# A change to a kernel

A Trainium2 kernel in Tile. Each change is traced through the code before it is run; then its result is given, and at the end why.

## The inputs

From the reference program:

~~~python
D_MODEL = 1024
BATCH = 1
SEQ = 512
DEPTH = 2
DEC_BATCH = 8
DEC_SEQ = 8
PAST_LEN = 4096
PAGE_SIZE = 128
N_AB = (DEPTH + 1) // 2
N_C = DEPTH // 2
RMS_EPS = 1e-6
LN_EPS = 1e-5
RET_HEADS = 4
RET_DK = 128
RET_DV = 128
RET_WIDTH = RET_HEADS * RET_DV
RET_CHUNK = 128
ROPE_BASE = 10000.0
GM_GROUPS = 4
GM_GROUP_DIM = 128
GM_WIDTH = GM_GROUPS * GM_GROUP_DIM
GM_CHUNK = 128
AB_SPLITS = [RET_HEADS * RET_DK, 2 * RET_HEADS * RET_DK, 2 * RET_HEADS * RET_DK + RET_WIDTH,
             2 * RET_HEADS * RET_DK + 2 * RET_WIDTH, 2 * RET_HEADS * RET_DK + 2 * RET_WIDTH + GM_WIDTH]
AB_IN = 2 * RET_HEADS * RET_DK + 2 * RET_WIDTH + 2 * GM_WIDTH
AB_OUT = RET_WIDTH + GM_WIDTH
SWA_HEADS = 16
SWA_KV_HEADS = 2
SWA_HD = 64
SWA_GROUP = SWA_HEADS // SWA_KV_HEADS
WINDOW = 128
SWA_SPLITS = [SWA_HEADS * SWA_HD, (SWA_HEADS + SWA_KV_HEADS) * SWA_HD]
SWA_IN = (SWA_HEADS + 2 * SWA_KV_HEADS) * SWA_HD
SWA_OUT = SWA_HEADS * SWA_HD
D_FF = 4 * D_MODEL
def setup_inputs(seed: int = 0) -> dict:
    key = jax.random.key(seed)
    ks = jax.random.split(key, 24)
    f32 = jnp.float32
    nrm = lambda k, shape, scale: jax.random.normal(k, shape, f32) * scale
    return {
        "x_prompt": nrm(ks[0], (BATCH, SEQ, D_MODEL), 1.0),
        "x_sample": nrm(ks[1], (DEC_BATCH, DEC_SEQ, D_MODEL), 1.0),
        "state_ret": nrm(ks[2], (N_AB, DEC_BATCH, RET_HEADS, RET_DK, RET_DV), 1.0),
        "cache_swa_k": nrm(ks[3], (N_C, DEC_BATCH, WINDOW, SWA_KV_HEADS, SWA_HD), 1.0),
        "cache_swa_v": nrm(ks[4], (N_C, DEC_BATCH, WINDOW, SWA_KV_HEADS, SWA_HD), 1.0),
        "norm_mix": 1.0 + nrm(ks[5], (DEPTH, D_MODEL), 0.05),
        "norm_mlp": 1.0 + nrm(ks[6], (DEPTH, D_MODEL), 0.05),
        "norm_final": 1.0 + nrm(ks[7], (D_MODEL,), 0.05),
        "ab_w_in": nrm(ks[8], (N_AB, D_MODEL, AB_IN), D_MODEL ** -0.5),
        "ab_w_s": nrm(ks[9], (N_AB, GM_GROUPS, GM_CHUNK, GM_CHUNK), GM_CHUNK ** -0.5),
        "ab_b_s": 1.0 + nrm(ks[10], (N_AB, GM_GROUPS, GM_CHUNK), 0.1),
        "ab_ln_g": 1.0 + nrm(ks[11], (N_AB, GM_GROUPS, GM_GROUP_DIM), 0.05),
        "ab_ln_b": nrm(ks[12], (N_AB, GM_GROUPS, GM_GROUP_DIM), 0.05),
        "ab_w_o": nrm(ks[13], (N_AB, AB_OUT, D_MODEL), AB_OUT ** -0.5),
        "swa_w_qkv": nrm(ks[14], (N_C, D_MODEL, SWA_IN), D_MODEL ** -0.5),
        "swa_b_qkv": nrm(ks[15], (N_C, SWA_IN), 0.02),
        "swa_sinks": nrm(ks[16], (N_C, SWA_HEADS), 0.5),
        "swa_w_o": nrm(ks[17], (N_C, SWA_OUT, D_MODEL), SWA_OUT ** -0.5),
        "swa_b_o": nrm(ks[18], (N_C, D_MODEL), 0.02),
        "mlp_w_up": nrm(ks[19], (DEPTH, D_MODEL, D_FF), D_MODEL ** -0.5),
        "mlp_w_down": nrm(ks[20], (DEPTH, D_FF, D_MODEL), D_FF ** -0.5),
    }
def setup_inputs(seed=0):
    import zlib
    import numpy as np
    out = dict(_drawn_inputs(seed))
    spreads = {}
    factors = {'swa_sinks': 8.0, 'swa_b_o': 4.74}
    for name, (base, spread) in spreads.items():
        noise = np.random.default_rng([zlib.crc32(name.encode()), seed]).standard_normal(out[name].shape)
        drawn = base * np.exp(spread * noise) if base else spread * noise
        out[name] = __import__('jax').numpy.asarray(drawn.astype(out[name].dtype))
    for name, factor in factors.items():
        out[name] = (out[name] * factor).astype(out[name].dtype)
    return out
~~~

## The kernel

This version passes the check below. Parts that the changes do not touch are left out, as marked.

~~~python
from contextlib import ExitStack
import numpy as np
import concourse.bacc as bacc
import concourse.bass as bass
import concourse.tile as tile
from concourse import mybir
from concourse.bass_utils import run_bass_kernel_spmd
from concourse._compat import with_exitstack
F32 = mybir.dt.float32
F32R = mybir.dt.float32r
AF = mybir.ActivationFunctionType
ALU = mybir.AluOpType
AX = mybir.AxisListType
PSUM = bass.MemoryType.PSUM
P = 128
D = 1024
KC = D // P
NP = 512
NS = 64
T = NP + NS
TH = T // 2
NB = NP // P
DB = 8
DL = 8
NH = 4
W = 128
FB = 8
PAST = 4096
SCALE_R = 128 ** -0.5
SCALE_S = 64 ** -0.5
RMS_EPS = 1e-6
LN_EPS = 1e-5
MINF = -1e30
NW = 21
NW1 = 26
NSB = 4
NK = 9
NW_ = 6
LATE = 5
LOG_G = np.log1p(-np.exp2(-5.0 - np.arange(NH, dtype=np.float32))).astype(np.float32)
def pow_g(h, e):
    return np.exp(LOG_G[h] * np.asarray(e, np.float32)).astype(np.float32)
def consts0():
    out, where = [], {}
    def put(name, a):
        a = np.asarray(a, np.float32)
        full = np.zeros((P, a.shape[1]), np.float32)
        full[: a.shape[0]] = a
        where[name] = (sum(x.shape[1] for x in out), a.shape[1])
        out.append(full)
    inv = (10000.0 ** (-np.arange(64, dtype=np.float64) / 64)).astype(np.float32)
    pos = np.concatenate([np.arange(NP), np.tile(PAST + np.arange(DL), DB)]).astype(np.float32)
# ... lines 53 to 60 left out
    row = [np.concatenate([pow_g(h, i + 1), np.tile(pow_g(h, np.arange(DL) + 1.0), DB)]) * sc for h in range(NH)]
# ... lines 62 to 66 left out
    same = (t[None, :] // DL == t[:, None] // DL) & (ds >= 0)
# ... lines 68 to 74 left out
def consts1():
# ... lines 76 to 85 left out
    for name, a in (("band", band), ("cache", cache), ("new", new)):
        where[name] = (off, a.shape[1])
        off += a.shape[1]
        parts.append(np.where(a, 0.0, MINF).astype(np.float32))
    return np.concatenate(parts, axis=1), where
C0, C0W, ROT = consts0()
C1, C1W = consts1()
COL = {"mix0": 0, "mlp0": 8, "mix1": 16, "mlp1": 24, "fin": 32, "b_o": 40, "b_qkv": 48, "sink_s": 58}
NCOL = 59
UNIT = ("P1", "P5", "P6", "P2", "P7", "P3", "P4")
SUMS = {"P1": "s1", "P5": "s2", "P2": "s3", "P6": "s4"}
FIRST_UNIT = ("P1", "P2", "P3", "P5", "P6", "P4", "P7")
@with_exitstack
def hybrid_step(ctx: ExitStack, tc: tile.TileContext, a, o):
    nc = tc.nc
    keep = ctx.enter_context(tc.tile_pool(name="keep", bufs=1))
    wp = ctx.enter_context(tc.tile_pool(name="wp", bufs=3))
    ps = ctx.enter_context(tc.tile_pool(name="ps", bufs=2, space=PSUM))
    def halves(ap):
        return ap.rearrange("p (a b) -> p a b", a=2)
    def half(hf):
        return slice(hf * TH, (hf + 1) * TH)
    def acc_tile():
        return ps.tile([P, 2, 512], F32, name="acc", tag="acc", bufs=2)
    def m_tile(name="m"):
        return ps.tile([P, 512], F32, name=name, tag="m", bufs=4)
    def ks(name, dt=F32):
        return keep.tile([P, T], dt, name=name, tag="ks", bufs=NK)
    eps_r = keep.tile([P, 1], F32, name="eps_r")
    nc.gpsimd.memset(eps_r, RMS_EPS)
    gfin = keep.tile([P, KC], F32, name="gfin")
    warm = keep.tile([P, 1], F32, name="warm")
    nc.scalar.activation(out=warm, in_=eps_r, func=AF.Abs_reciprocal_sqrt)
    cols = keep.tile([P, NCOL], F32, name="cols")
    nc.scalar.dma_start(out=cols, in_=a["cols"])
    bq8 = keep.tile([P, KC], F32, name="bq8")
    nc.gpsimd.tensor_scalar(out=bq8, in0=cols[:, COL["b_qkv"]:COL["b_qkv"] + KC], scalar1=SCALE_S, scalar2=None,
                            op0=ALU.mult)
    nc.gpsimd.tensor_scalar(out=gfin, in0=cols[:, COL["fin"]:COL["fin"] + KC], scalar1=-0.5, scalar2=None,
                            op0=ALU.mult)
    h, first = [], []
    for c in range(KC):
        t = keep.tile([P, T], F32, name=f"h{c}")
        nc.sync.dma_start(out=t, in_=a["xT"][c])
        h.append(t)
        if c % 2 == 0:
            raw = wp.tile([P, 512], F32, name="rawf", tag="raw", bufs=3)
            nc.sync.dma_start(out=raw, in_=a["w_first"][c // 2])
            first.append(raw)
    idle = ks("idle")
    nc.vector.memset(idle, 0.0)
    cold = m_tile("cold")
    for _ in range(9):
        nc.tensor.matmul(cold[:, 0:P], lhsT=idle[:, 0:P], rhs=idle[:, 0:P], start=True, stop=True)
    ident = keep.tile([P, P], F32, name="ident")
# ... lines 141 to 143 left out
    ones_d = keep.tile([P, P], F32, name="ones_d")
    nc.gpsimd.memset(ones_d, 1.0 / D)
    ones_dr = keep.tile([P, P], F32R, name="ones_dr")
    nc.gpsimd.tensor_copy(out=ones_dr, in_=ones_d)
    w_in, w_qkv = a["w_in"], a["w_qkv"]
    Q, K, V, G, U, GV = ([w_in[4 * j + i] for i in range(4)] for j in range(6))
    order = [V[1], Q[0], K[1], Q[1], V[2], K[2], Q[2], V[3], K[3], Q[3], *GV, *G, *U]
    jobs = [(("left", "right")[j], i) for i in range(len(order)) for j in range(2)]
    spare = []
    def add_pieces(aps):
        for ap in aps:
            jobs.extend([("left", len(order)), ("right", len(order))])
            order.append(ap)
    def add_unit(pair, first):
        jobs.extend((n, len(order)) for n in (FIRST_UNIT if first else UNIT))
        order.extend(pair)
    def add_units(w):
        for m in range(KC // 2):
            add_unit([w[m, i] for i in range(2)], m == 0)
            if m % 2:
                spare.append(len(order) - 1)
    def mlp_order(l, last):
        up, dn = a[f"w_up{l}"], a[f"w_dn{l}"]
        for r in range(32 // FB):
            add_pieces([up[r * FB + f] for f in range(FB)])
            for m in range(KC // 2):
                if last and r == 32 // FB - 1 and m == KC // 2 - 1:
                    add_pieces([dn[r, m, i] for i in range(2)])
                    continue
                add_unit([dn[r, m, i] for i in range(2)], m == 0)
                if m % 2:
                    spare.append(len(order) - 1)
    add_units(a["w_o0"])
    mlp_order(0, False)
    add_pieces([w_qkv[j] for j in (8, 9, 0, 1, 2, 3, 4, 5, 6, 7)])
    add_pieces([a["w_o1"][c] for c in range(KC)])
    mlp_order(1, True)
    raws, parts, owed, spare_open = [], [], [], [False]
    used, done, summed = [0], [0], [0]
    sums, sum_pool = {}, [None]
    def split_into(src, hi, lo, eng=None):
        nc.scalar.copy(out=hi, in_=src)
        (eng or nc.vector).tensor_tensor(out=lo, in0=src, in1=hi.bitcast(F32), op=ALU.subtract)
    def load_to(n):
        while len(raws) < min(n, len(order)):
            if len(raws) in spare:
                raw = sum_pool[0].tile([P, 1024], F32, name="raw", tag="q", bufs=1)
            else:
                raw = wp.tile([P, 1024], F32, name="raw", tag="raw", bufs=3)
            nc.sync.dma_start(out=raw, in_=order[len(raws)].rearrange("p k c -> p (k c)"))
            raws.append(raw)
    def load_free():
        while len(raws) < len(order):
            n = len(raws)
            if n in spare:
                free = spare_open[0] and all(i < done[0] for i in spare if i < n)
            else:
                same = [i for i in range(n) if i not in spare]
                free = len(same) < 3 or same[-3] < done[0]
            if not free:
                break
            load_to(n + 1)
    def blocks_of(i):
        load_to(i + 2)
        return {"a11": raws[i][:, 0:512], "a12": raws[i][:, 512:1024],
                "a21": raws[i + 1][:, 0:512], "a22": raws[i + 1][:, 512:1024]}
    def total(k, i):
        if (k, i) not in sums:
            b = blocks_of(i)
            x, y = {"s1": ("a21", "a22"), "s2": ("s1", "a11"), "s3": ("a21", "a11"), "s4": ("s2", "a12")}[k]
            x = b[x] if x in b else total(x, i)
            sums[k, i] = sum_pool[0].tile([P, 512], F32, name=k, tag="sum", bufs=4)
            nc.vector.tensor_tensor(out=sums[k, i], in0=x, in1=b[y], op=ALU.add)
        return sums[k, i]
    SOURCE = {"P1": "a11", "P2": "a12", "P4": "a22", "P5": "s1", "P6": "s2", "P7": "s3", "P3": "s4"}
    def prepare():
        n, i = jobs[len(parts)]
        if n in ("left", "right"):
            load_to(i + 1)
            src = raws[i][:, 0:512] if n == "left" else raws[i][:, 512:1024]
        else:
            src = blocks_of(i).get(SOURCE[n])
            src = total(SOURCE[n], i) if src is None else src
        hi, lo = (wp.tile([P, 512], F32R, name=t, tag=t, bufs=NW_) for t in ("whi", "wlo"))
        nc.scalar.copy(out=hi, in_=src)
        owed.append((src, hi, lo, n, i))
        parts.append((hi, lo))
    def split_high(n):
        while len(parts) < min(n, len(jobs)):
            prepare()
    def split_low(n=1):
        for _ in range(min(n, len(owed))):
            src, hi, lo, n_, i = owed.pop(0)
            nc.vector.tensor_tensor(out=lo, in0=src, in1=hi.bitcast(F32), op=ALU.subtract)
            if n_ == "P2":
                total("s4", i)
                total("s3", i)
            if n_ in ("right", "P2", "P4"):
                done[0] = i + (2 if n_ == "P4" else 1)
    def split_to(n):
        while len(parts) < min(n, len(jobs)):
            prepare()
            split_low(len(owed))
    def ahead_to(n):
        n = min(n, len(jobs))
        while len(parts) < n or owed:
            while summed[0] < min(len(parts) + 2, len(jobs)):
                job, i = jobs[summed[0]]
                k = SUMS.get(job)
                if k:
                    total(k, i)
                summed[0] += 1
            if len(parts) < n:
                prepare()
            split_low()
        load_free()
    def take(n):
        i = used[0]
        used[0] += n
        split_to(i + n)
        return parts[i:i + n]
    def pieces(n, ahead=1):
        i = used[0]
        split_to(i + 2 * n + 2 * ahead)
        load_to(done[0] + 2)
        return take(2 * n)
    def block(outs, w, x, sides, start, stop):
        for si, (w_, x_) in enumerate(((w[0], x[0]), (w[0], x[1]), (w[1], x[0]))):
            for hf, out in zip(sides, outs):
                nc.tensor.matmul(out, lhsT=w_, rhs=x_[:, hf if isinstance(hf, slice) else half(hf)],
                                 start=(start and si == 0), stop=(stop and si == 2))
    def product(out, w, x, ks_, start, stop, by_block=False):
        pairs = ((0, 0), (0, 1), (1, 0))
        if by_block:
            steps = [(k, s) for k in ks_ for s in ((0, 0), (1, 0), (0, 1))]
        else:
            steps = [(k, s) for s in pairs for k in ks_]
        for n, (k, (wi, xi)) in enumerate(steps):
            nc.tensor.matmul(out, lhsT=w[wi][:, k * P:(k + 1) * P], rhs=x(k)[xi], start=(start and n == 0),
                             stop=(stop and n == len(steps) - 1), skip_group_check=True)
    def cut(piece, k):
        return [w[:, (k % 4) * P:(k % 4 + 1) * P] for w in piece[k // 4]]
    def gemm(xs, outs=None, sides=(0, 1), mid=None, ahead=1):
        n = len(xs)
        view = None
        if outs is None:
            acc = acc_tile()
            outs, view = [acc[:, hf, 0:TH] for hf in range(2)], acc[:, :, 0:TH]
        got = pieces(n // 8, ahead)
        for k in range(n):
            for fn in (mid or {}).get(k, ()):
                fn()
            block(outs, cut(got, k), xs[k], sides, k == 0, k == n - 1)
        return view
    slot = [0]
    due = {}
    def later(d, fn):
        due.setdefault(slot[0] + d, []).append(fn)
    def stages():
        for fn in due.pop(slot[0], []):
            fn()
        slot[0] += 1
    def drain():
        while due:
            stages()
    def chunk(xs, evac):
        evac(gemm(xs))
        stages()
    def newton(x, r0, out):
        nc.vector.tensor_tensor(out=x, in0=x, in1=r0, op=ALU.mult)
        nc.vector.tensor_scalar(out=x, in0=x, scalar1=-0.5, scalar2=1.5, op0=ALU.mult, op1=ALU.add)
        nc.vector.tensor_tensor(out=out, in0=x, in1=r0, op=ALU.mult)
    def two_parts(sq, temp):
        hi, lo = temp("sqh", F32R), temp("sql", F32R)
        split_into(sq, hi, lo)
        return hi, lo
    def mean_rsqrt(ones_r, sq, out, temp, parts_=None):
        hi, lo = parts_ or two_parts(sq, temp)
        r0, x = temp("rs0"), temp("rsx")
        for hf in range(2):
            ms = m_tile("ms")
            nc.tensor.matmul(ms[:, 0:TH], lhsT=ones_r, rhs=hi[:, half(hf)], start=True, stop=False)
            nc.tensor.matmul(ms[:, 0:TH], lhsT=ones_r, rhs=lo[:, half(hf)], start=False, stop=True)
            nc.scalar.activation(out=r0[:, half(hf)], in_=ms[:, 0:TH], func=AF.Abs_reciprocal_sqrt, bias=eps_r)
            nc.vector.scalar_tensor_tensor(out=x[:, half(hf)], in0=ms[:, 0:TH], scalar=RMS_EPS, in1=r0[:, half(hf)],
                                           op0=ALU.add, op1=ALU.mult)
        newton(x, r0, out)
    class Norm:
        def __init__(self, gcol):
            self.gcol, self.xs, self.ssq = gcol, [], None
        def chunk(self, c, eng=None):
            self.operands(c)
            self.square(c, eng=eng)
        def operands(self, c):
            g = cols[:, self.gcol + c:self.gcol + c + 1]
            hi = keep.tile([P, T], F32R, name="xhi", tag="xhi", bufs=KC)
            lo = keep.tile([P, T], F32R, name="xlo", tag="xlo", bufs=KC)
            nc.scalar.activation(out=hi, in_=h[c], func=AF.Copy, scale=g)
            nc.vector.scalar_tensor_tensor(out=lo, in0=h[c], scalar=g, in1=hi.bitcast(F32),
                                           op0=ALU.mult, op1=ALU.subtract)
            self.xs.append((hi, lo))
        def square(self, c, pool=False, add=True, eng=None):
            sq = ks("ssq" if c == 0 else "sq")
            if pool:
                nc.gpsimd.tensor_tensor(out=sq, in0=h[c], in1=h[c], op=ALU.mult)
            else:
                nc.scalar.activation(out=sq, in_=h[c], func=AF.Square)
            if not add:
                return sq
            if c == 0:
                self.ssq = sq
            else:
                (eng or nc.gpsimd).tensor_tensor(out=self.ssq, in0=self.ssq, in1=sq, op=ALU.add)
        def finish(self, parts_=None):
            self.rstd = ks("rstd")
            mean_rsqrt(ones_dr, self.ssq, self.rstd, ks, parts_)
            self.rv = halves(self.rstd)
    def add_residual(dc, view, bias=None):
        hv = halves(h[dc])
        if bias is None:
            nc.vector.tensor_tensor(out=hv, in0=view, in1=hv, op=ALU.add)
        else:
            nc.vector.scalar_tensor_tensor(out=hv, in0=view, scalar=bias, in1=hv, op0=ALU.add, op1=ALU.add)
    def mlp(norm, nxt):
        with tc.tile_pool(name="mlp", bufs=2) as mp:
            sum_pool[0] = mp
            with tc.manual_schedule(engines={mybir.EngineType.DVE, mybir.EngineType.Activation}):
                left = rounds_of(norm, nxt, mp)
            if nxt is None:
                last_unit(*left)
    class Closing(Norm):
        def operands(self, c):
            pass
    def rounds_of(norm, nxt, mp):
        rounds, closing = 32 // FB, Closing(COL["fin"])
        def up():
            acc, got = acc_tile(), take(2)
            for k in range(KC):
                block([acc[:, hf, 0:TH] for hf in range(2)], cut(got, k), norm.xs[k], (0, 1), k == 0, k == KC - 1)
            ahead_to(used[0] + NW_ - 2)
            return acc[:, :, 0:TH]
        def flat(v):
            return v.rearrange("p a b -> p (a b)")
        for r in range(rounds):
            acts, firsts = [], []
            for p in range(FB // 2):
                q = mp.tile([P, 8, TH], F32, name="q", tag="q", bufs=1)
                hi = mp.tile([P, 7, TH], F32R, name="ahi", tag="ahi", bufs=FB // 2)
                lo = mp.tile([P, 7, TH], F32R, name="alo", tag="alo", bufs=FB // 2)
                for j in range(2):
                    view = up()
                    if r == 0 and p == 0 and j == 0:
                        norm.finish()
                    t = mp.tile([P, T], F32, name="t", tag="t")
                    nc.vector.scalar_tensor_tensor(out=halves(t), in0=view, scalar=0.0, in1=norm.rv,
                                                   op0=ALU.max, op1=ALU.mult)
                    if p == FB // 2 - 1 and j == 1:
                        ahead_to(used[0] + NW_ - 1)
                    seg = slice(2 * j, 2 * j + 2)
                    nc.scalar.activation(out=flat(q[:, seg]), in_=t, func=AF.Square)
                def two(s0, s1):
                    nc.scalar.copy(out=hi[:, s0 - 1:s1 - 1], in_=q[:, s0:s1])
                    nc.vector.tensor_tensor(out=lo[:, s0 - 1:s1 - 1], in0=q[:, s0:s1],
                                            in1=hi.bitcast(F32)[:, s0 - 1:s1 - 1], op=ALU.subtract)
                b12 = q[:, 0]
                combine(*(q[:, i] for i in range(8)))
                two(1, 4)
                two(4, 8)
                acts.append([[t_[:, i] for i in range(7)] for t_ in (hi, lo)])
                if nxt is None and r == rounds - 1:
                    bh, bl = (mp.tile([P, TH], F32R, name=n, tag=n, bufs=FB // 2) for n in ("b12h", "b12l"))
                    split_into(b12, bh, bl)
                    firsts.append((bh, bl))
            between = []
            spare_open[0] = True
            for m in range(KC // 2):
                if r == rounds - 1 and m == KC // 2 - 1 and nxt is None:
                    break
                down_unit(acts, m, m == 0, between, nxt or closing)
                between = [2 * m, 2 * m + 1] if r == rounds - 1 else []
            spare_open[0] = False
        if nxt is None:
            for c in between:
                closing.chunk(c, nc.vector)
        return acts, firsts, closing
    def combine(b12, b11, b22, b21, t1, t2, t3, t4):
        nc.vector.tensor_tensor(out=t1, in0=b11, in1=b12, op=ALU.subtract)
        nc.vector.scalar_tensor_tensor(out=t2, in0=t1, scalar=-1.0, in1=b22, op0=ALU.mult, op1=ALU.subtract)
        nc.vector.tensor_tensor(out=t3, in0=b22, in1=b12, op=ALU.subtract)
        nc.vector.scalar_tensor_tensor(out=t4, in0=t2, scalar=-1.0, in1=b21, op0=ALU.mult, op1=ALU.subtract)
    def down_unit(acts, m, first, between, nxt, fresh=False):
        operand = {"P1": 0, "P2": 2, "P3": 1, "P5": 3, "P6": 4, "P7": 5, "P4": 6}
        row1, row2 = h[2 * m], h[2 * m + 1]
        both = acc_tile()
        x, v = both[:, 0, 0:TH], both[:, 1, 0:TH]
        n2, n1 = slice(0, TH), slice(TH, T)
        def bank(name):
            return m_tile(name)[:, 0:TH]
        def run(n, out, start, stop=True, ks_=range(4), w=None, ahead=NW_ - 1):
            w = w or take(1)[0]
            product(out, w, lambda k: [t[operand[n]] for t in acts[k]], ks_, start, stop, m == KC // 2 - 1)
            if ahead:
                ahead_to(used[0] + ahead)
        def to_h(row, cols_, src, op):
            nc.vector.tensor_tensor(out=row[:, cols_], in0=row[:, cols_], in1=src, op=op)
        def shared(src):
            to_h(row1, n2, src, ALU.add)
            to_h(row2, n2, src, ALU.subtract)
# ... lines 452 to 482 left out
        nc.scalar.copy(out=y, in_=x)
# ... lines 484 to 490 left out
        nc.scalar.copy(out=z, in_=x)
# ... lines 492 to 496 left out
        w_ = bank("w")
        nc.scalar.copy(out=w_, in_=z)
# ... lines 499 to 516 left out
    def output_units(acts, nxt):
        between, spare_open[0] = [], True
        for m in range(KC // 2):
            down_unit(acts, m, m == 0, between, nxt, m == 0)
            between = [2 * m, 2 * m + 1]
        spare_open[0] = False
    def last_unit(acts, firsts, closing):
# ... lines 524 to 526 left out
        def factor(side, last):
            ms = m_tile("msf")[:, 0:TH]
            nc.tensor.matmul(ms, lhsT=ones_d, rhs=ssq[:, side], start=True, stop=False)
            nc.tensor.matmul(ms, lhsT=ones_d, rhs=last, start=False, stop=True)
            r0, x, r = (ks(n)[:, 0:TH] for n in ("rs0", "rsx", "rsf"))
            nc.scalar.activation(out=r0, in_=ms, func=AF.Abs_reciprocal_sqrt, bias=eps_r)
            nc.vector.scalar_tensor_tensor(out=x, in0=ms, scalar=RMS_EPS, in1=r0, op0=ALU.add, op1=ALU.mult)
            nc.vector.tensor_tensor(out=x, in0=x, in1=r0, op=ALU.mult)
            nc.vector.scalar_tensor_tensor(out=r, in0=x, scalar=-3.0, in1=r0, op0=ALU.add, op1=ALU.mult)
            return r
        def write(side, r, chunks):
            for c in chunks:
                src = h[c][:, side]
                dst = ys[c - c0][:, side] if c >= c0 else src
                nc.vector.scalar_tensor_tensor(out=dst, in0=src, scalar=gfin[:, c:c + 1], in1=r,
                                               op0=ALU.mult, op1=ALU.mult)
                queue = nc.scalar if side.start and c % 2 else nc.sync
                queue.dma_start(out=o["y"][:, c, side], in_=dst)
        def sums(hf, j, ssq):
            side = half(hf)
            hv = h[c0 + j][:, side]
            nc.vector.tensor_tensor(out=hv, in0=dn[hf, j], in1=hv, op=ALU.add)
            sq = ks("sqf")[:, 0:TH]
            nc.scalar.activation(out=sq, in_=hv, func=AF.Square)
            if j == 0:
                nc.gpsimd.tensor_tensor(out=ssq[:, side], in0=ssq[:, side], in1=sq, op=ALU.add)
            return sq
        dn, r0 = {}, None
        for hf in range(2):
# ... lines 556 to 568 left out
    def mixer0(norm, nxt):
        with tc.tile_pool(name="mx0", bufs=2) as wide, ExitStack() as early:
            mp = early.enter_context(tc.tile_pool(name="mx0e", bufs=2))
            def w(name, dt=F32):
                return wide.tile([P, T], dt, name=name, tag="w", bufs=NW)
            def con(name):
                off, wd = C0W[name]
                return cst[:, off:off + wd]
            accs = [acc_tile() for _ in range(2)]
            rest = []
            for c in range(KC):
# ... lines 580 to 582 left out
                if c % 2 == 0:
                    hi = wp.tile([P, 512], F32R, name="whf", tag="whi", bufs=NW_)
                    lo = wp.tile([P, 512], F32R, name="wlf", tag="wlo", bufs=NW_)
# ... lines 586 to 604 left out
            cst = mp.tile([P, C0.shape[1]], F32, name="cst", bufs=1)
# ... lines 606 to 615 left out
            ones_v = mp.tile([P, P], F32R, name="ones_v", bufs=1)
            nc.gpsimd.tensor_scalar(out=ones_v, in0=ones_d, scalar1=float(D // P), scalar2=None, op0=ALU.mult)
            eps_l = mp.tile([P, 1], F32, name="eps_l", bufs=1)
# ... lines 619 to 636 left out
            def rest_of(first, rest, src, make):
                hi, lo = make("ohi", F32R), make("olo", F32R)
                split_into(src, hi, lo)
                for i in range(2):
                    first.append(halves(hi)[:, i])
                    rest.append(halves(lo)[:, i])
            def rotary(view, out):
                t1, t2 = w("t1"), w("t2")
                nc.vector.tensor_tensor(out=halves(t1), in0=view, in1=halves(cosr), op=ALU.mult)
                nc.vector.tensor_tensor(out=halves(t2[0:64]), in0=view[64:128], in1=halves(sinr[64:128]), op=ALU.mult)
                nc.vector.tensor_tensor(out=halves(t2[64:128]), in0=view[0:64], in1=halves(sinr[0:64]), op=ALU.mult)
                nc.gpsimd.tensor_tensor(out=out, in0=t1, in1=t2, op=ALU.add)
            def to_tokens(src):
                tp, tq = m_tile("tp"), m_tile("tq")
                for n in range(NB):
                    nc.tensor.transpose(out=tp[:, n * P:(n + 1) * P], in_=src[:, n * P:(n + 1) * P], identity=ident)
                nc.tensor.transpose(out=tq[0:NS, 0:P], in_=src[:, NP:T], identity=ident)
                return tp, tq
            vts, kts, kTs, qTs, s0s, ons = {}, {}, {}, {}, {}, {}
            def v_out(hd, view):
# ... lines 657 to 663 left out
                def tokens():
# ... lines 665 to 667 left out
                    vs = mp.tile([NS, P], F32, name="vs", tag="vs")
                    nc.scalar.copy(out=vs, in_=tq[0:NS, 0:P])
                    vms = []
                    v2 = [mp.tile([P, P], F32R, name=n_, tag=n_) for n_ in ("v2h", "v2l")]
# ... lines 672 to 676 left out
                    for i in range(2):
                        vm = mp.tile([P, DB, P], F32R, name=f"vm{i}", bufs=1)
# ... lines 679 to 683 left out
            def k_out(hd, view):
                kT = kTs[hd] = w("kT")
                rotary(view, kT)
                def tokens():
                    tp, tq = to_tokens(kT)
                    kt = w("kt")[:, 0:NP].rearrange("p (n c) -> p n c", n=NB)
                    nc.scalar.activation(out=kt, in_=tp, func=AF.Copy, scale=con("kdec")[:, hd:hd + 1])
                    ks_ = mp.tile([NS, P], F32, name="ks_", tag="ks_")
                    nc.scalar.activation(out=ks_, in_=tq[0:NS, 0:P], func=AF.Copy,
                                         scale=con("kdecs")[0:NS, hd:hd + 1])
                    k2 = mp.tile([P, P], F32R, name="k2", tag="k2")
                    nc.scalar.copy(out=k2[0:NS], in_=ks_)
                    nc.vector.tensor_tensor(out=k2[NS:P], in0=ks_, in1=k2.bitcast(F32)[0:NS], op=ALU.subtract)
                    kts[hd] = kt, k2
                later(1, tokens)
            def q_out(hd, view):
                s0 = s0s[hd] = mp.tile([P, DB, P], F32, name="s0", tag="s0")
                nc.sync.dma_start(out=s0, in_=a["s0"][hd])
                qT = qTs[hd] = w("qT")
                rotary(view, qT)
                qd = w("qd")
                dec = con("qdec")[:, hd * (P + NS):(hd + 1) * (P + NS)]
                nc.gpsimd.tensor_tensor(out=qd[:, 0:NP].rearrange("p (n i) -> p n i", n=NB),
                                        in0=qT[:, 0:NP].rearrange("p (n i) -> p n i", n=NB),
                                        in1=dec[:, None, 0:P].broadcast_to([P, NB, P]), op=ALU.mult)
                nc.gpsimd.tensor_tensor(out=qd[:, NP:T], in0=qT[:, NP:T], in1=dec[:, P:P + NS], op=ALU.mult)
                later(1, lambda: scores(hd, qd))
            def scores(hd, qd):
# ... lines 712 to 729 left out
                cxs = mp.tile([P, 2, P], F32, name="cxs", tag="cxs")
# ... lines 731 to 735 left out
                sds = mp.tile([NS, NS], F32, name="sds", tag="sds")
# ... lines 737 to 744 left out
                later(1, lambda: mix(hd, qd, sd, sds, st, cxs))
            def mix(hd, qd, sd, sds, st, cxs):
                s0 = s0s[hd]
                (vt, vs, vms), (kt, k2) = vts[hd], kts[hd]
                g8 = float(pow_g(hd, DL))
                oT = w("oT")
                op_ = m_tile("op")
                for n in range(NB):
                    s_ = slice(n * P, (n + 1) * P)
                    nc.tensor.matmul(op_[:, s_], lhsT=vt[:, n, :], rhs=sd[:, n, :], start=True, stop=(n == 0))
                    if n > 0:
                        nc.tensor.matmul(op_[:, s_], lhsT=st[:, n - 1, :], rhs=qd[:, s_], start=False, stop=True)
                os_ = m_tile("os")
                nc.tensor.matmul(os_[:, 0:NS], lhsT=vs, rhs=sds, start=True, stop=False)
                for grp in range(2):
                    nc.tensor.matmul(os_[:, 32 * grp:32 * (grp + 1)], lhsT=cxs[:, grp, :], rhs=con("sel"),
                                     start=False, stop=(grp == 1))
                nc.scalar.copy(out=oT[:, 0:NP], in_=op_)
                nc.scalar.copy(out=oT[:, NP:T], in_=os_[:, 0:NS])
                for hf in range(2):
                    bs = slice(hf * 4, (hf + 1) * 4)
                    kvs = m_tile("kvs")
                    for i in range(2):
                        nc.tensor.matmul(kvs, lhsT=k2, rhs=vms[i][:, bs, :], start=(i == 0), stop=(i == 1))
                    nc.vector.scalar_tensor_tensor(out=s0[:, bs, :].rearrange("p b v -> p (b v)"),
                                                   in0=s0[:, bs, :].rearrange("p b v -> p (b v)"),
                                                   scalar=g8, in1=kvs, op0=ALU.mult, op1=ALU.add)
                nc.sync.dma_start(out=o["ret_s"][:, hd].rearrange("b d v -> d b v"), in_=s0)
                osq = w("osq")
                nc.scalar.activation(out=osq, in_=oT, func=AF.Square)
                osq_parts = two_parts(osq, w)
                def normalise():
                    ro = w("ro")
                    mean_rsqrt(ones_v, osq, ro, w, osq_parts)
                    nc.gpsimd.tensor_tensor(out=oT, in0=oT, in1=ro, op=ALU.mult)
                    ons[hd] = oT
                later(1, normalise)
            def gate_out(hd, view):
                gz = w("gz")
                nc.vector.tensor_tensor(out=halves(gz), in0=view, in1=rv, op=ALU.mult)
                nc.scalar.activation(out=gz, in_=gz, func=AF.Silu)
                nc.vector.tensor_tensor(out=gz, in0=gz, in1=ons[hd], op=ALU.mult)
                keep_out(hd, gz)
            oms = {}
            def gv_out(g, view):
                gz = w("gvz")
                nc.vector.tensor_tensor(out=halves(gz), in0=view, in1=rv, op=ALU.mult)
                nc.scalar.activation(out=gz, in_=gz, func=AF.Gelu)
                later(1, lambda: layernorm(g, gz))
            def layernorm(g, gz):
                tp, tq = to_tokens(gz)
                blocks = [(P, tp[:, n * P:(n + 1) * P]) for n in range(NB)] + [(NS, tq[0:NS, 0:P])]
                mv = mp.tile([P, NB + 1, 2], F32, name="mv", tag="mv")
                nc.gpsimd.memset(mv, 1.0)
                for n, (rows_, src) in enumerate(blocks):
                    bst = mp.tile([P, 6], F32, name="bst", tag="bst", bufs=4)
# ... lines 801 to 803 left out
                r0, x, rl = (mp.tile([P, NB + 1], F32, name=n_, tag=n_) for n_ in ("rl0", "rlx", "rl"))
# ... lines 805 to 807 left out
                gvn = mp.tile([P, NB + 1, P], F32, name="gvn", tag="gvn", bufs=3)
# ... lines 809 to 835 left out
            def u_out(g, view):
                gu = w("gu")
                nc.vector.tensor_tensor(out=halves(gu), in0=view, in1=rv, op=ALU.mult)
                nc.scalar.activation(out=gu, in_=gu, func=AF.Gelu)
                nc.vector.tensor_tensor(out=gu, in0=gu, in1=oms[g], op=ALU.mult)
                keep_out(4 + g, gu)
# ... lines 842 to 852 left out
            for hd in (2, 3):
                if hd == 3:
                    rows = mp.tile([P, 3 * 512], F32, name="rows", bufs=1)
# ... lines 856 to 860 left out
            for g in range(4):
                chunk(xs, lambda v: gv_out(g, v))
                if g == 0:
                    wst = mp.tile([P, NH, P], F32, name="wst", bufs=1)
                    nc.sync.dma_start(out=wst, in_=a["wst"])
                    ws8 = mp.tile([NS, NH, NS], F32, name="ws8", bufs=1)
# ... lines 867 to 875 left out
            end = early.enter_context(tc.tile_pool(name="mx0l", bufs=2))
            sum_pool[0] = end
            late[0] = lambda name, dt: end.tile([P, T], dt, name=name, tag="late", bufs=14)
# ... lines 879 to 885 left out
    def mixer1(norm, nxt):
        with tc.tile_pool(name="mx1", bufs=2) as mp:
            def w(name, dt=F32):
                return mp.tile([P, T], dt, name=name, tag="w", bufs=NW1)
            def con(name):
                off, wd = C1W[name]
                return cst[:, off:off + wd]
            cst = mp.tile([P, C1.shape[1]], F32, name="cst1", bufs=1)
            nc.sync.dma_start(out=cst, in_=a["c1"])
            sinks = mp.tile([P, 16], F32, name="sinks", bufs=1)
# ... lines 896 to 900 left out
            rows_of = [slice(0, 64), slice(64, 128)]
            def scaled(view):
                z = w("z")
                if isinstance(view, list):
                    for hf in range(2):
                        nc.vector.tensor_tensor(out=z[:, half(hf)], in0=view[hf], in1=norm.rv[:, hf], op=ALU.mult)
                else:
                    nc.vector.tensor_tensor(out=halves(z), in0=view, in1=norm.rv, op=ALU.mult)
                return z
# ... lines 910 to 912 left out
            def keys():
                norm.finish()
                nc.vector.tensor_tensor(out=halves(kT), in0=kview, in1=norm.rv, op=ALU.mult)
                nc.scalar.activation(out=kT, in_=kT, func=AF.Identity, bias=bq[:, 8:9])
            def stacked():
                for kv, kr in enumerate(rows_of):
                    for ds_ in rows_of:
                        nc.scalar.copy(out=kst[kv][0][ds_], in_=kT[kr, 0:NP])
                    own = kst[kv][0].bitcast(F32)
                    for ds_ in rows_of:
                        nc.gpsimd.tensor_tensor(out=kst[kv][1][ds_], in0=kT[kr, 0:NP], in1=own[kr], op=ALU.subtract)
            vt = w("vt")[:, 0:NP].rearrange("p (n c) -> p n c", n=NB)
            kvs = mp.tile([NS, 2, P], F32, name="kvs", bufs=1)
            vs = kvs[:, 0, :]
            def v_out(view):
                vT = scaled(view)
                nc.scalar.activation(out=vT, in_=vT, func=AF.Identity, bias=bq[:, 9:10])
                def tokens():
# ... lines 931 to 938 left out
                    klast = mp.tile([P, P], F32, name="klast", bufs=1)
# ... lines 940 to 951 left out
            qs = mp.tile([P, DB, KC, DL], F32, name="qs", bufs=1)
            outs = [None] * KC
            ss, pts = {}, {}
            def get_out(c):
                if outs[c] is None:
                    if c < LATE:
                        outs[c] = w("ohi", F32R), w("olo", F32R)
                    else:
                        outs[c] = tuple(keep.tile([P, T], F32R, name="o" + t, tag=t, bufs=KC) for t in ("xhi", "xlo"))
                return outs[c]
            def softmax(s, m, cuts, sink, tag, eng):
                cnt = len(cuts)
                nm = mp.tile([P, cnt], F32, name="nmax", tag=tag + "n", bufs=4)
                nc.vector.tensor_scalar(out=nm, in0=m, scalar1=-1.0, scalar2=None, op0=ALU.mult)
                den = mp.tile([P, cnt], F32, name="den", tag=tag + "d", bufs=3)
# ... lines 967 to 969 left out
                es = mp.tile([P, cnt], F32, name="es", tag=tag + "e", bufs=3)
# ... lines 971 to 981 left out
            def q_out(c, view):
                z = scaled(view)
                nc.scalar.activation(out=qs[:, :, c, :], in_=z[:, NP:T].rearrange("p (b l) -> p b l", b=DB),
                                     func=AF.Identity, bias=bq8[:, c:c + 1], scale=SCALE_S)
                qf = z[:, 0:NP]
                nc.scalar.activation(out=qf, in_=qf, func=AF.Identity, bias=bq8[:, c:c + 1], scale=SCALE_S)
                q = [w(f"q{kv}", F32R)[:, 0:NP] for kv in range(2)]
                for kv in range(2):
                    rs, other = rows_of[kv], rows_of[1 - kv]
                    nc.scalar.copy(out=q[kv][rs], in_=qf[rs])
                    nc.gpsimd.tensor_tensor(out=q[kv][other], in0=qf[rs], in1=q[kv].bitcast(F32)[rs], op=ALU.subtract)
                return q
            def scores(c, q, kv, np_):
                hd = kv * 8 + c
                sink = sinks[:, hd:hd + 1]
                if np_ == 0:
                    ss[c, kv] = (mp.tile([P, NB, 2 * P], F32, name="s", tag="s", bufs=NSB),
                                 mp.tile([P, NB], F32, name="smax", tag="smm", bufs=4))
# ... lines 1000 to 1017 left out
            def transpose_p(c, kv, np_):
                s = ss[c, kv][0]
                if np_ == 0:
                    pts[c, kv] = mp.tile([P, NB, 2, P], F32, name="pT", tag="pT", bufs=3)
# ... lines 1022 to 1048 left out
            def each(fn, *args):
                return [lambda x=x: fn(*args, *x) for x in heads]
            samp = {}
            def sample_scores():
# ... lines 1053 to 1065 left out
                for hf in range(2):
                    s = mp.tile([P, 4, W + NS], F32, name="sS", tag="s", bufs=NSB)
                    m = mp.tile([P, 4], F32, name="smaxS", tag="smm", bufs=4)
# ... lines 1069 to 1077 left out
            def sample_transpose():
                samp["pT"] = []
                for hf in range(2):
                    s = samp["s"][hf]
                    pT = mp.tile([P, 4, 2, P], F32, name="pTS", tag="pT", bufs=3)
# ... lines 1083 to 1133 left out
            got = [pieces(1) for _ in range(2)]
            def part(j, hf, ks_):
                for k in ks_:
                    block([accs[j][:, hf, 0:TH]], cut(got[j], k), outs[k], [hf], k == 0, k == KC - 1)
            def run(fns):
                for fn in fns:
                    fn()
# ... lines 1141 to 1159 left out
            part(0, 1, range(0, 7))
            part(0, 0, [7])
            part(1, 0, [7])
            part(0, 1, [7])
            for dc in range(KC):
                if dc == 1:
                    part(1, 1, range(KC))
                if dc < 2:
                    view = accs[dc][:, :, 0:TH]
                else:
                    view = gemm(outs)
                add_residual(dc, view, cols[:, COL["b_o"] + dc:COL["b_o"] + dc + 1])
                nxt.chunk(dc)
    n_mix0, n_mlp0, n_mix1, n_mlp1 = (Norm(COL[n]) for n in ("mix0", "mlp0", "mix1", "mlp1"))
# ... lines 1174 to 1177 left out
OUTS = {
# ... lines 1179 to 1187 left out
def layouts(i):
    def chunks(w):
        r, c = w.shape
        return w.reshape(r // P, P, c // P, P).transpose(2, 1, 0, 3)
    def down(w):
        r = len(w) // D
        return w.reshape(r, 4, 2, P, 4, 2, P).transpose(0, 4, 5, 3, 2, 1, 6).reshape(r, 4, 2, P, 8, P)
    def cols(v):
        return v.reshape(-1, P).T
    x = np.concatenate([i["x_prompt"][0], i["x_sample"].reshape(NS, D)])
    wq = i["swa_w_qkv"][0]
    wq = np.concatenate([wq[:, :D].reshape(D, 2, 8, 64).transpose(0, 2, 1, 3).reshape(D, D), wq[:, D:]], axis=1)
    bq = i["swa_b_qkv"][0]
    bq = np.concatenate([bq[:D].reshape(2, 8, 64).transpose(1, 0, 2).reshape(D), bq[D:]])
    wo1 = i["swa_w_o"][0].reshape(2, 8, 64, D).transpose(1, 0, 2, 3).reshape(D, D)
    ws = i["ab_w_s"][0]
    sinks = i["swa_sinks"][0]
    w_in = chunks(i["ab_w_in"][0])
    out = {
        "w_first": np.stack([w_in[8], w_in[4]], axis=2).reshape(P, 4, 512).transpose(1, 0, 2),
        "xT": x.T.reshape(KC, P, T),
        "cols": np.concatenate([cols(i["norm_mix"][0]), cols(i["norm_mlp"][0]), cols(i["norm_mix"][1]),
                                cols(i["norm_mlp"][1]), cols(i["norm_final"]), cols(i["swa_b_o"][0]), cols(bq),
                                np.repeat(sinks, DL)[:, None]], axis=1),
        "rows": np.concatenate([i["ab_ln_g"][0].reshape(-1), i["ab_ln_b"][0].reshape(-1), i["ab_b_s"][0].reshape(-1)]),
        "sinks": sinks,
        "w_in": w_in,
        "w_o0": down(i["ab_w_o"][0])[0],
        "wst": ws.transpose(2, 0, 1),
        "ws8": np.tile(ws[:, :DL, :DL].transpose(2, 0, 1), (DB, 1, DB)),
        "s0": i["state_ret"][0].transpose(1, 2, 0, 3),
        "w_qkv": chunks(wq),
        "w_o1": chunks(wo1),
        "ckT": i["cache_swa_k"][0].transpose(2, 3, 0, 1).reshape(P, DB, W),
        "cache_k": i["cache_swa_k"][0].reshape(DB, W, P),
        "cache_v": i["cache_swa_v"][0].reshape(DB, W, P),
        "c0": C0,
        "c1": C1,
        "rot": ROT,
    }
    for l in range(2):
        out[f"w_up{l}"] = chunks(i["mlp_w_up"][l])
        out[f"w_dn{l}"] = down(i["mlp_w_down"][l])
    return {k: np.ascontiguousarray(v) for k, v in out.items()}
def kernel(**inputs):
    arrays = layouts({k: np.asarray(v) for k, v in inputs.items()})
    nc = bacc.Bacc("TRN2", target_bir_lowering=False, num_devices=1)
    a = {k: nc.dram_tensor("in_" + k, v.shape, F32, kind="ExternalInput").ap() for k, v in arrays.items()}
    o = {k: nc.dram_tensor("out_" + k, s, F32, kind="ExternalOutput").ap() for k, s in OUTS.items()}
    with tile.TileContext(nc) as tc:
        hybrid_step(tc, a, o)
    r = run_bass_kernel_spmd(nc, [{"in_" + k: v for k, v in arrays.items()}], core_ids=[0]).results[0]
    y = r["out_y"].transpose(2, 1, 0).reshape(T, D)
    return (
        np.ascontiguousarray(y[:NP]).reshape(1, NP, D),
        np.ascontiguousarray(y[NP:]).reshape(DB, DL, D),
        r["out_ret_p"].reshape(1, 1, NH, P, P),
        r["out_ret_s"].reshape(1, DB, NH, P, P),
        r["out_gm"].reshape(1, DB, DL, 512),
        r["out_ck_p"].reshape(1, 1, W, 2, 64),
        r["out_cv_p"].reshape(1, 1, W, 2, 64),
        r["out_ck_s"].reshape(1, DB, W, 2, 64),
        r["out_cv_s"].reshape(1, DB, W, 2, 64),
    )
~~~

## The check

Each version is built for the chip and then run in the instruction-level simulator with its race detector on. The run must end, and the outputs must be finite and agree with the reference within bounds. A version can fail by a data race, a semaphore race, a deadlock, NaN or inf, wrong values, a read of memory that it has not written, or a refusal by the build. The simulator fills memory that was never written with NaN and refuses most reads of bytes that still belong to an earlier tile. Tile gives a tile its slot at its first write; tiles of one tag take their slots in the order in which the code first writes them, while other ready work may be reordered; a deadlock over slots is found when the kernel is built.

## Change 1, to the kernel above

~~~diff
--- before.py
+++ after.py
@@ -94,6 +94,7 @@
 NCOL = 59
 UNIT = ("P1", "P5", "P6", "P2", "P7", "P3", "P4")
 SUMS = {"P1": "s1", "P5": "s2", "P2": "s3", "P6": "s4"}
+MIX = ((0, 1), (1, 0), (1, 1), (2, 0))
 FIRST_UNIT = ("P1", "P2", "P3", "P5", "P6", "P4", "P7")
 @with_exitstack
 def hybrid_step(ctx: ExitStack, tc: tile.TileContext, a, o):
@@ -157,6 +158,8 @@
     def add_unit(pair, first):
         jobs.extend((n, len(order)) for n in (FIRST_UNIT if first else UNIT))
         order.extend(pair)
+    def in_units(r, p):
+        return r > 0 and p % 2 == 1
     def add_units(w):
         for m in range(KC // 2):
             add_unit([w[m, i] for i in range(2)], m == 0)
@@ -165,7 +168,12 @@
     def mlp_order(l, last):
         up, dn = a[f"w_up{l}"], a[f"w_dn{l}"]
         for r in range(32 // FB):
-            add_pieces([up[r * FB + f] for f in range(FB)])
+            for p in range(FB // 2):
+                pair = [up[r * FB // 2 + p, i] for i in range(2)]
+                if in_units(r, p):
+                    add_unit(pair, False)
+                else:
+                    add_pieces(pair)
             for m in range(KC // 2):
                 if last and r == 32 // FB - 1 and m == KC // 2 - 1:
                     add_pieces([dn[r, m, i] for i in range(2)])
@@ -376,12 +384,71 @@
             pass
     def rounds_of(norm, nxt, mp):
         rounds, closing = 32 // FB, Closing(COL["fin"])
+        operand = {"P1": 0, "P2": 2, "P3": 1, "P5": 3, "P6": 4, "P7": 5, "P4": 6}
+        mixed = []
         def up():
             acc, got = acc_tile(), take(2)
-            for k in range(KC):
-                block([acc[:, hf, 0:TH] for hf in range(2)], cut(got, k), norm.xs[k], (0, 1), k == 0, k == KC - 1)
+            for n, k in enumerate((0, 1, 2, 4, 5, 6, 3, 7)):
+                block([acc[:, hf, 0:TH] for hf in range(2)], cut(got, k), norm.xs[2 * (k % 4) + k // 4], (0, 1),
+                      n == 0, n == KC - 1)
             ahead_to(used[0] + NW_ - 2)
             return acc[:, :, 0:TH]
+        def mix(i):
+            a, b = 2 * i, 2 * i + 1
+            ga, gb = (cols[:, norm.gcol + c:norm.gcol + c + 1] for c in (a, b))
+            one, two_ = slice(TH, T), slice(0, TH)
+            t1, t3, u2, u4 = (mp.tile([P, TH], F32, name=n, tag="sum", bufs=4) for n in ("x1", "x3", "x2", "x4"))
+            nc.scalar.activation(out=t3, in_=h[a][:, two_], func=AF.Copy, scale=ga)
+            for out, src, g, in1, op in ((t1, h[a][:, one], ga, t3, ALU.subtract), (t3, h[b][:, two_], gb, t3, ALU.subtract),
+                                         (u2, h[b][:, two_], gb, t1, ALU.add), (u4, h[b][:, one], gb, u2, ALU.subtract)):
+                nc.vector.scalar_tensor_tensor(out=out, in0=src, scalar=g, in1=in1, op0=ALU.mult, op1=op)
+            place = [ks("xn") for _ in range(4)] if i % 2 else [mp.tile([P, T], F32, name="xn", tag="xn", bufs=8)
+                                                                        for _ in range(4)]
+            place = [halves(t.bitcast(F32R))[:, j] for t in place for j in range(2)]
+            his, los = place[0:4], place[4:8]
+            for src, sign, hi, lo in zip((t1, u2, t3, u4), (1, -1, 1, -1), his, los):
+                nc.scalar.activation(out=hi, in_=src, func=AF.Copy, scale=float(sign))
+                nc.vector.scalar_tensor_tensor(out=lo, in0=src, scalar=float(sign), in1=hi.bitcast(F32),
+                                               op0=ALU.mult, op1=ALU.subtract)
+            parts_ = []
+            for part, mine in zip(range(2), (his, los)):
+                xa, xb = norm.xs[a][part], norm.xs[b][part]
+                parts_.append([xa[:, one], xb[:, two_], xb[:, one]] + mine)
+            mixed.append(parts_)
+        def up_unit(q):
+            both = acc_tile()
+            x, f = both[:, 0, 0:TH], both[:, 1, 0:TH]
+            def run(n, out, start, ahead=NW_ - 1):
+                product(out, take(1)[0], lambda k: [t[operand[n]] for t in mixed[k]], range(4), start, True, True)
+                if ahead:
+                    ahead_to(used[0] + ahead)
+            def copied(name, src):
+                out = m_tile(name)[:, 0:TH]
+                nc.scalar.copy(out=out, in_=src)
+                ahead_to(used[0] + NW_ - 1)
+                return out
+            def scaled(seg, src, op):
+                nc.vector.scalar_tensor_tensor(out=q[:, seg], in0=src, scalar=0.0, in1=norm.rv[:, seg % 2],
+                                               op0=op, op1=ALU.mult)
+            run("P1", x, True, 0)
+            y = copied("y", x)
+            run("P5", f, True)
+            run("P6", x, False, 0)
+            z = copied("z", x)
+            nc.scalar.copy(out=q[:, 3], in_=f)
+            run("P2", y, False)
+            scaled(1, y, ALU.max)
+            run("P7", z, False, 0)
+            w_ = copied("w", z)
+            nc.vector.tensor_tensor(out=q[:, 2], in0=z, in1=q[:, 3], op=ALU.add)
+            scaled(2, q[:, 2], ALU.min)
+            run("P3", x, False)
+            nc.vector.tensor_tensor(out=q[:, 0], in0=x, in1=q[:, 3], op=ALU.add)
+            scaled(0, q[:, 0], ALU.max)
+            nc.scalar.activation(out=flat(q[:, 0:2]), in_=flat(q[:, 0:2]), func=AF.Square)
+            run("P4", w_, False)
+            scaled(3, w_, ALU.min)
+            nc.scalar.activation(out=flat(q[:, 2:4]), in_=flat(q[:, 2:4]), func=AF.Square)
         def flat(v):
             return v.rearrange("p a b -> p (a b)")
         for r in range(rounds):
@@ -390,17 +457,20 @@
                 q = mp.tile([P, 8, TH], F32, name="q", tag="q", bufs=1)
                 hi = mp.tile([P, 7, TH], F32R, name="ahi", tag="ahi", bufs=FB // 2)
                 lo = mp.tile([P, 7, TH], F32R, name="alo", tag="alo", bufs=FB // 2)
-                for j in range(2):
+                if in_units(r, p):
+                    up_unit(q)
+                for j in range(0 if in_units(r, p) else 2):
                     view = up()
                     if r == 0 and p == 0 and j == 0:
                         norm.finish()
-                    t = mp.tile([P, T], F32, name="t", tag="t")
-                    nc.vector.scalar_tensor_tensor(out=halves(t), in0=view, scalar=0.0, in1=norm.rv,
+                    seg = slice(2 * j, 2 * j + 2)
+                    nc.vector.scalar_tensor_tensor(out=q[:, seg], in0=view, scalar=0.0, in1=norm.rv,
                                                    op0=ALU.max, op1=ALU.mult)
                     if p == FB // 2 - 1 and j == 1:
                         ahead_to(used[0] + NW_ - 1)
-                    seg = slice(2 * j, 2 * j + 2)
-                    nc.scalar.activation(out=flat(q[:, seg]), in_=t, func=AF.Square)
+                    nc.scalar.activation(out=flat(q[:, seg]), in_=flat(q[:, seg]), func=AF.Square)
+                    if r == 0 and (p, j) in MIX:
+                        mix(MIX.index((p, j)))
                 def two(s0, s1):
                     nc.scalar.copy(out=hi[:, s0 - 1:s1 - 1], in_=q[:, s0:s1])
                     nc.vector.tensor_tensor(out=lo[:, s0 - 1:s1 - 1], in0=q[:, s0:s1],
@@ -1192,6 +1262,8 @@
     def down(w):
         r = len(w) // D
         return w.reshape(r, 4, 2, P, 4, 2, P).transpose(0, 4, 5, 3, 2, 1, 6).reshape(r, 4, 2, P, 8, P)
+    def up(w):
+        return w.reshape(4, 2, P, 16, 2, P).transpose(3, 4, 2, 1, 0, 5).reshape(16, 2, P, 8, P)
     def cols(v):
         return v.reshape(-1, P).T
     x = np.concatenate([i["x_prompt"][0], i["x_sample"].reshape(NS, D)])
@@ -1226,12 +1298,12 @@
         "rot": ROT,
     }
     for l in range(2):
-        out[f"w_up{l}"] = chunks(i["mlp_w_up"][l])
+        out[f"w_up{l}"] = up(i["mlp_w_up"][l])
         out[f"w_dn{l}"] = down(i["mlp_w_down"][l])
     return {k: np.ascontiguousarray(v) for k, v in out.items()}
 def kernel(**inputs):
     arrays = layouts({k: np.asarray(v) for k, v in inputs.items()})
-    nc = bacc.Bacc("TRN2", target_bir_lowering=False, num_devices=1)
+    nc = bacc.Bacc("TRN2", target_bir_lowering=False, num_devices=1, dynamic_dma_scratch_size=4096)
     a = {k: nc.dram_tensor("in_" + k, v.shape, F32, kind="ExternalInput").ap() for k, v in arrays.items()}
     o = {k: nc.dram_tensor("out_" + k, s, F32, kind="ExternalOutput").ap() for k, s in OUTS.items()}
     with tile.TileContext(nc) as tc:
~~~

### Trace

1. Hunks in order.
   - `MIX` lists four (p, j) points.
   - `in_units` and `mlp_order`: for r > 0 and odd p, an up pair becomes seven `UNIT` jobs instead of four left/right jobs.
   - `up()` takes its K chunks in a new order.
   - `mix` writes tags `sum` (4), `xn` (8, new) and `ks` (9).
   - `up_unit` uses one `acc` tile, three `m` banks and `q`.
   - The round loop drops tag `t` and writes `q` directly.
   - `layouts.up` gives w_up the shape [16,2,P,8,P].
   - `dynamic_dma_scratch_size=4096` is passed to `Bacc`.

2. Weight layout. `reshape(4,2,P,16,2,P).transpose(3,4,2,1,0,5)` gives [pair, j, row, k2, k4, col]. Slot k = 4*k2 + k4 therefore holds K chunk 2*k4 + k2. `norm.xs[2 * (k % 4) + k // 4]` gives chunk 0 for k=0, chunk 1 for k=4 and chunk 7 for k=7, which match. The order (0,1,2,4,5,6,3,7) names each k once, and start and stop follow n. Pair index `r * FB // 2 + p` = 4r+p gives output chunks 8r+2p+j, the old numbering.

3. Is the seven-product algebra right? Take columns 1 = `one` and 2 = `two_`, with B11 = xa one, B12 = xa two, B21 = xb one, B22 = xb two.
   - `t1` = B11−B12, `t3` = B22−B12, `u2` = B22+t1, `u4` = B21−u2. The second `t3` write comes after `t1` has read the first.
   - Operand list: 0 = B11, 1 = B22, 2 = B21, 3 = t1, 4 = −u2, 5 = t3, 6 = −u4.
   - Weight sums: s1 = a21+a22, s2 = s1+a11, s3 = a21+a11, s4 = s2+a12.
   - With the top weight row negated, these are Winograd's sums up to sign. Every product is then the negated Winograd product except P4, which keeps its sign.
   - y = P1+P2 = a11B11 + a12B21, which is row 1, column one: segment 1, `max`, `rv[:,1]`. Correct.
   - q2 = z+P5 is minus row 2, column two: segment 2 with `min`, and the square removes the sign.
   - q0 = x+q3 is row 1, column two: segment 0, half 0.
   - w_+P4 is minus row 2, column one: segment 3, half 1.
   - `combine` still receives b12, b11, b22, b21 in q0..q3. The algebra holds.

4. First reads. Does `mix` read h before the down units change it? All four points lie in r=0, p ≤ 2, and the down units come after p=3. Units start at r=1, so `mixed` has four entries by then, appended in the order i = 0..3. `norm.finish()` runs at (0,0,0), before any `norm.rv` read. `flat` is bound before the first call.

5. Tag `sum`, four slots. Could weight sums hold slots while `mix` wants four? At (2,0), `used` is 10 within the round, `ahead_to` stops at 14 parts and sums look at most two jobs on. Jobs 0..15 are left/right, so no total exists in this round yet. Each `mix` has emitted its last reads before the next writes. The first total comes at (2,1), after `mix(3)`.

6. `sum` where an up unit meets `FIRST_UNIT`. The new s1 is asked for when P3 of the old unit has been split; old s1 was last read by P5 and s2. New s3 follows after P4 is prepared, when old s1..s4 have all been read: s3 by P7, s4 by P3. Four slots suffice.

7. Tag `raw`, three slots. At r=1, p=0 has pieces j0, j1 and the unit has j2, j3. The s1 request comes with three parts prepared; by then `load_free` has loaded j3 into j0's slot. Both splits of j0 are emitted, because `split_low()` follows each `prepare()`. For the p=3 pair (i, i+1) and then the m=0 pair, raw i+3 takes raw i's slot. Reads of raw i end with P2; s1 of m=0 is asked for later. No wait points forward.

8. Tag `q`, one slot, shared with spare raws. Can look-ahead open a spare while `q` is live? At the end of p=3 parts reach used+5 and sums reach seven jobs: exactly m=0's unit, whose two raws are not spare. `load_free` is barred by `spare_open`. Closes.

9. Tag `ks`, nine slots. `finish` temporaries are dead before mix 1. Mix 1 and mix 3 hold 4+4, plus `rstd`: nine exactly. Does a strict ring break it? Already `finish` needs `sql` while `ssq` is read, after ssq, seven sq and sqh, so slots come from a free pool. The next ks requests seen are the closing or next norm's squares in round 3's down units, after the last up unit has read xn. Mixes 0 and 2 take the eight `xn` slots.

10. `whi`/`wlo`, six slots. `ahead_to(used+5)` leaves five parts unread; the sixth slot belongs to a product already emitted. ACT and DVE keep program order here, and each wait in `up_unit` is on something emitted before it.

11. PSUM. `both` spans two banks; P1 and P5 start theirs with `start=True`. `y`, `z` and `w_` are written by `nc.scalar.copy` and then accumulated with start False. The Trainium skill's PSUM page says ScalarE writes do not touch the written bits, so the bits must already be set on columns 0..287. By r=1 the m banks have passed through four down units of the same width, and the passing unit also copies into m banks. `ms` also writes 0:TH. No narrower start occurs in the mlp in the printed lines. Parts of `down_unit` are left out, so the first setting of all four banks is not visible. A bank never used in round 0 is the remaining doubt.

12. Operand rules. Each DVE instruction reads at most one PSUM operand: `z` with `q[:,3]`, `x` with `q[:,3]`, `src` with `norm.rv`. PSUM outputs are fp32. `f` is copied to `q[:,3]` on ACT. The xn tiles are F32 but are written and read through F32R views, with the subtrahend viewed as F32, so products get rounded operands.

13. Space in bytes per partition.
    - keep: h 18432, ks 20736, xhi/xlo 36864, three 512-byte matrices 1536, cols 256, small 128 = 77952.
    - wp: raw 12288 + whi/wlo 24576 = 36864.
    - mlp: q 9216, ahi/alo 64512, sum 8192, b12 9216, xn 18432 = 109568.
    - Sum 224384. The SBUF page gives 224 KiB less the scratch, here about 225,100, so about 700 remain.
    - Before: 210560 of about 212,800. Left-out lines (ident, `last_unit`'s `ys`) could have held up to about 2,200 bytes; whether they hold over about 700 cannot be formed. A full `ys` pair from `keep` under a tag of its own would already have overflowed.
    - Printed DMAs issue from sync and scalar, which use no scratch ring; left-out ones cannot be judged.

14. Weighing. No certain fault appears. Riskiest is accumulation onto ACT-copied `m` banks, closed as far as printed by round 0's down units of equal width. After it comes the margin of about 700 bytes. The forecast is a pass, with a build refusal for space as the likeliest alternative.

Verdict before the run: it passes the check (chance of passing: 80 in 100).

### Result

The version passed the check.

## Why change 1 passed

A near version deadlocked:

~~~text
DeadlockException: Deadlock detected!
Tile raw_3875 (needed by I-3876, InstDMACopy from kernel.py::201) is waiting for a slot of tag 'q' of pool 'mlp' (bufs=1); all of that tag's slots are held by q_3656.
Tile x3_3725 (needed by I-3728, InstActivation from kernel.py::401) is waiting for a slot of tag 'sum' of pool 'mlp' (bufs=4); all of that tag's slots are held by s1_3638, s2_3718, s3_3708, s4_3720.
Tile raw_3879 (needed by I-3880, InstDMACopy from kernel.py::201) is waiting for a slot of tag 'raw' (without tag= or offset=, a tile's tag is its name) of pool 'wp' (bufs=3); all of that tag's slots are held by raw_3560, raw_3644, raw_3877.
[cut]
~~~

From that version to this one:

~~~diff
--- before.py
+++ after.py
@@ -95,5 +95,5 @@
 UNIT = ("P1", "P5", "P6", "P2", "P7", "P3", "P4")
 SUMS = {"P1": "s1", "P5": "s2", "P2": "s3", "P6": "s4"}
-MIX = ((1, 0), (1, 1), (2, 0), (3, 0))
+MIX = ((0, 1), (1, 0), (1, 1), (2, 0))
 FIRST_UNIT = ("P1", "P2", "P3", "P5", "P6", "P4", "P7")
 @with_exitstack
~~~

The tightest place is tag `sum`, four slots, shared by `mix` and the weight sums. `MIX = ((0, 1), (1, 0), (1, 1), (2, 0))` puts the last `mix` at (2,0). There `used` is 10, `ahead_to(used[0] + NW_ - 2)` stops at 14 parts, and `summed` cannot pass job 15. Jobs 0..15 of round 0 are all left/right, so no weight sum exists yet.

The near version differs only in that line and puts its last `mix` at (3,0). There `used` is 14 and `ahead_to` runs to 18. Job 16 (P1) has already formed s1 in the look-ahead at (2,1), and job 17 (P2) forms s3 here. Splitting P2 then calls `total("s4", i)`, which first makes s2. That order, s1, s3, s2, s4, is the order of the ids s1_3638, s3_3708, s2_3718, s4_3720 in the message.

Their remaining readers are the splits of P3, P5, P6 and P7, written after `mix` on the same manually ordered ACT and DVE queues. x3_3725, the first `sum` tile that `mix` writes, waits for a slot those later instructions must free. The `q` and `raw` waits in the message likely follow from that stall.

The deciding rule comes from the code's slot count and issue order; the message confirms it.

The trace in hindsight. The forecast was right. Step 5 decided it: it recounts to 14 parts and jobs 0..15 at (2,0), and it is the margin that the near version loses. Step 8 is false in one number: "sums reach seven jobs". The last pass of `ahead_to` starts with four parts beyond `used`, so `summed` reaches six jobs; all six belong to m=0's unit, so its finding about spare raws stands. Step 11 rested on left-out lines of `down_unit` for the written bits of the `m` banks, and step 13 on left-out allocations for its margin of about 700 bytes. The pass settles both for this build and the simulator; neither was run on a chip.

To carry over. When new scratch tiles share a tag with tiles that a look-ahead allocates, count at each call site how far the look-ahead has already run, and whether the holders' last reads are written before the new tiles' first writes.
